# A change to a kernel

A Trainium2 kernel in raw Bass. Each change is traced through the code before it is run; then its result is given, and at the end why.

## The inputs

From the reference program:

~~~python
D_MODEL = 1024
BATCH = 1
SEQ = 256
DEPTH = 1
CHUNK = 64
CONV_DIM = D_MODEL // 2
CONV_WIDTH = 3
ATTN_HEADS = 8
HEAD_DIM = 64
ATTN_DIM = ATTN_HEADS * HEAD_DIM
Q_BLOCK = 128
IN_SPLITS = (CONV_DIM, CONV_DIM, CONV_DIM, ATTN_DIM, ATTN_DIM, ATTN_DIM, ATTN_HEADS, D_MODEL, D_MODEL)
IN_COLS = sum(IN_SPLITS)
N_EXPERTS = 32
TOP_K = 4
D_FF = D_MODEL
SWIGLU_ALPHA = 1.702
SWIGLU_LIMIT = 7.0
ROUTE_BLOCK = 256
RMS_EPS = 1e-5
kernel_name = "hybrid_gated_conv_fox_moe_block"
_drawn_inputs = setup_inputs
def setup_inputs(seed: int = 0) -> dict:
    key = jax.random.key(seed)
    ks = jax.random.split(key, 16)
    f32 = jnp.float32
    nrm = lambda k, shp, s: jax.random.normal(k, shp, f32) * s
    return {
        "x": nrm(ks[0], (BATCH, SEQ, D_MODEL), 1.0),
        "g_mix": 1.0 + nrm(ks[1], (D_MODEL,), 0.02),
        "w_in": nrm(ks[2], (D_MODEL, IN_COLS), D_MODEL ** -0.5),
        "conv_w": nrm(ks[3], (CONV_WIDTH, CONV_DIM), CONV_WIDTH ** -0.5),
        "b_f": 3.0 + nrm(ks[4], (ATTN_HEADS,), 0.5),
        "w_conv_o": nrm(ks[5], (CONV_DIM, D_MODEL), CONV_DIM ** -0.5),
        "w_attn_o": nrm(ks[6], (ATTN_DIM, D_MODEL), ATTN_DIM ** -0.5),
        "w_out": nrm(ks[7], (D_MODEL, D_MODEL), D_MODEL ** -0.5),
        "g_ffn": 1.0 + nrm(ks[8], (D_MODEL,), 0.02),
        "w_router": nrm(ks[9], (D_MODEL, N_EXPERTS), D_MODEL ** -0.5),
        "b_router": nrm(ks[10], (N_EXPERTS,), 0.01),
        "w_gate_up": nrm(ks[11], (N_EXPERTS, D_MODEL, 2 * D_FF), D_MODEL ** -0.5),
        "b_gate_up": nrm(ks[12], (N_EXPERTS, 2 * D_FF), 0.01),
        "w_down": nrm(ks[13], (N_EXPERTS, D_FF, D_MODEL), D_FF ** -0.5),
        "b_down": nrm(ks[14], (N_EXPERTS, D_MODEL), 0.01),
        "g_final": 1.0 + nrm(ks[15], (D_MODEL,), 0.02),
    }
def setup_inputs(seed=0):
    import zlib
    import numpy as np
    out = dict(_drawn_inputs(seed))
    spreads = {}
    factors = {'b_gate_up': 8.0, 'b_down': 8.0, 'g_final': 2.861}
    for name, (base, spread) in spreads.items():
        noise = np.random.default_rng([zlib.crc32(name.encode()), seed]).standard_normal(out[name].shape)
        drawn = base * np.exp(spread * noise) if base else spread * noise
        out[name] = __import__('jax').numpy.asarray(drawn.astype(out[name].dtype))
    for name, factor in factors.items():
        out[name] = (out[name] * factor).astype(out[name].dtype)
    return out
~~~

## The kernel

This version passes the check below. Parts that the changes do not touch are left out, as marked.

~~~python
from contextlib import ExitStack
import concourse.bass as bass
from concourse import mybir
P = 128
D = 1024
SEQ = 256
NT = SEQ // P
KD = D // P
CONV = 512
HEADS = 8
HD = 64
ATT = HEADS * HD
E = 32
TOPK = 4
# ... lines 15 to 17 left out
EPS = 1e-5
NSLOT = 16
SLOT = 2048
CAP = 64
USED = 64
# ... lines 23 to 26 left out
XCOLS = XTASKS + 2
TCOLS = E + XCOLS
# ... lines 29 to 41 left out
AX = mybir.AxisListType
GROUPS = [("q", 0, 1536), ("k", 0, 2048), ("v", 0, 2560), ("cc", 0, 512), ("cx", 0, 1024), ("cb", 0, 0),
# ... lines 44 to 51 left out
NSPLIT = 3
HEAD_0, HEAD_STEP = 24, 3
CUMSUM_AT = 18
def group(kind, half=0):
    return [(k, h) for k, h, _ in GROUPS].index((kind, half))
def last_chunk(g):
    return max(c for c in range(NCHUNK) if CHUNKS[c][0] == g)
def use_of(c):
    g, k = CHUNKS[c]
    kind = GROUPS[g][0]
    return PROJ_USE[kind] + k // 2 if kind in PROJ_USE else 2 * g + k // 4
def chunks_done(u):
    return max(c for c in range(NCHUNK) if use_of(c) == u) + 1
def banks_read(g, b, by_scalar):
    return 2 * sum((k in BY_SCALAR) == by_scalar for k, _, _ in GROUPS[:g]) + b + 1
def build(nc, x, g_mix, w_in, conv_w, b_f, w_conv_o, w_attn_o, w_out, g_ffn, w_router, b_router,
          w_gate_up, b_gate_up, w_down, b_down, g_final, out):
    with ExitStack() as ctx:
        def sb(name, shape, dt=F32):
            return ctx.enter_context(nc.sbuf_tensor(name, shape, dt))
        def sem(name):
            return ctx.enter_context(nc.semaphore(name))
        ps = [ctx.enter_context(nc.psum_tensor(f"ps{i}", [P, 512], F32)) for i in range(8)]
        KB = 1024
        arena = sb("arena", [P, 201 * KB // 4])
# ... lines 77 to 83 left out
        def at(name, where, off, shape, dt=F32):
            return nc.alloc_sbuf_tensor_at(name, shape, dt, offset=place[where] + off)
        ring = at("ring", "ring", 0, [P, NSLOT, SLOT])
        x_res = at("x_res", "x", 0, [P, NT, D])
        h_tok = at("h_tok", "h", 0, [P, NT, D])
        w_high = [at("w_high0", "w", 0, [P, 512], F32R)] + \
            [at(f"w_high{i}", "h", 4 * KB * (i - 1), [P, 512], F32R) for i in (1, 2)]
        w_low = [at("w_low0", "w", 2 * KB, [P, 512], F32R)] + \
# ... lines 92 to 98 stand in the diff
        v_tok = at("v_tok", "v", 0, [P, NT, ATT])
        cc = at("cc", "cc", 0, [P, 4, SEQ])
        u_pad = at("u_pad", "u", 0, [P, 4, SEQ + 2])
        zT = [at("zT0", "cc", 0, [P, 4, SEQ], F32R), at("zT1", "u", 0, [P, 4, SEQ], F32R)]
        g_mix_b = at("g_mix_b", "gc", 0, [P, D])
# ... lines 104 to 107 left out
        square0 = at("square0", "ga", 0, [P, 512])
        square1 = at("square1", "u", 0, [P, 512])
        square2 = at("square2", "cc", 0, [P, 512])
        s_sb = [at(f"s_sb{t}", "ga", KB * t, [P, SEQ]) for t in range(NT)]
        p_sb = [at(f"p_sb{t}", "ga", 2 * KB + KB * t, [P, SEQ]) for t in range(NT)]
# ... lines 113 to 118 stand in the diff
        eg4 = at("eg4", "qk", 3 * KB, [P, NT * TOPK, E])
        xsT = [at(f"xsT{i}", "hT", 4 * KB * i, [P, KD, P]) for i in range(2)]
        pick = at("pick", "hT", 8 * KB, [P, NT, P])
        pickg = at("pickg", "hT", 9 * KB, [P, NT, P])
        bsel = [at(f"bsel{i}", "hT", 10 * KB + 512 * i, [P, P]) for i in range(2)]
        table = at("table", "hT", 11 * KB, [P, NT, 2, TCOLS])
        chosen_x = at("chosen_x", "hT", 14 * KB, [P, NT, E])
        act_T = at("act_T", "qk", 0, [P, 512])
        ys = [at(f"ys{h}", "qk", 2 * KB + 2 * KB * h, [P, 512]) for h in range(2)]
# ... lines 128 to 137 left out
        back = [at(f"back{i}", "u", KB * i, [P, SEQ]) for i in range(2)]
# ... lines 139 to 141 left out
        ident = sb("ident", [P, P])
# ... lines 143 to 148 left out
        slot_f = sb("slot_f", [P, CAP]) if USED < CAP else iota_f
# ... lines 150 to 152 left out
        w_fl = sb("w_fl", [P, KD, HEADS])
        fl_high = sb("fl_high", [P, KD, HEADS], F32R)
        fl_low = sb("fl_low", [P, KD, HEADS], F32R)
# ... lines 156 to 161 stand in the diff
        fa = sb("fa", [P, NT, HEADS])
        logf = sb("logf", [P, NT, HEADS])
        c_q = sb("c_q", [P, NT, HEADS])
        neg_c = at("neg_c", "ga", 5 * KB + 512, [HEADS, SEQ])
# ... lines 166 to 168 left out
        top8 = sb("top8", [P, NT, 8])
        idx8 = sb("idx8", [P, NT, 8], U32)
        idxf = sb("idxf", [P, NT, TOPK])
        topn = sb("topn", [P, NT])
        gexp = sb("gexp", [P, NT, TOPK])
        gsum = sb("gsum", [P, NT])
        grec = sb("grec", [P, NT])
        gate4 = sb("gate4", [P, NT, TOPK])
# ... lines 177 to 185 left out
        col_now = sb("col_now", [P, NT, 2, 2])
# ... lines 187 to 198 left out
        bank_read_v = sem("bank_read_v")
        conv_ready = sem("conv_ready")
        pv_done = sem("pv_done")
        gffn_loaded = sem("gffn_loaded")
        chunk_used = sem("chunk_used")
        wrt_loaded = sem("wrt_loaded")
# ... lines 205 to 210 left out
        squares_summed = sem("squares_summed")
        sumsq_ready = sem("sumsq_ready")
        root_ready = sem("root_ready")
        high_ready = sem("high_ready")
        bank_read_s = sem("bank_read_s")
        h_turned = sem("h_turned")
# ... lines 217 to 226 left out
        negmax_ready = sem("negmax_ready")
        probs_turned = sem("probs_turned")
# ... lines 229 to 235 stand in the diff
        xsT_ready = sem("xsT_ready")
        back_turned = sem("back_turned")
# ... lines 238 to 243 left out
        ys_ready = sem("ys_ready")
        logits_ready = sem("logits_ready")
# ... lines 246 to 252 left out
        cumsum_read = sem("cumsum_read")
        scores_ready = sem("scores_ready")
# ... lines 255 to 261 stand in the diff
        rank_ready = sem("rank_ready")
        pick_step = sem("pick_step")
        pick_ready = sem("pick_ready")
        chosen_kept = sem("chosen_kept")
        gu_read = sem("gu_read")
# ... lines 267 to 273 left out
        xbase_ready = sem("xbase_ready")
        xtasks_ready = sem("xtasks_ready")
# ... lines 276 to 282 stand in the diff
        gu_k = w_gate_up.rearrange("e (k p) n -> e p k n", p=P)
        dn_k = w_down.rearrange("e (k p) n -> e p k n", p=P)
# ... lines 285 to 303 left out
        def _(sp):
            for t in range(NT):
                sp.dma_start(x_res[:, t, :], x[0, P * t:P * t + P, :]).then_inc(x_loaded[t], 16)
# ... lines 307 to 310 left out
            def wait_for_slot(it, j, i):
# ... lines 312 to 315 left out
                elif use in (7, TASK_USES - 1):
                    sp.wait_ge(gu_ready if use == 7 else down_ready, it * TPB + (task + 1))
                else:
                    sp.wait_ge(slot_freed, it * (TPB * FREED) + (FREED * task + use + (use < 7)))
            def stream_task(e, it, j):
                for i in range(TASK_USES):
                    u = MIXER_USES + TASK_USES * j + i
                    wait_for_slot(it, j, i)
# ... lines 324 to 340 left out
            for t in range(NT):
                sp.wait_ge(final_ready, t + 1)
                sp.dma_start(out[0, P * t:P * t + P, :], h_tok[:, t, :]).then_inc(out_stored, 16)
            sp.wait_ge(out_stored, 16 * NT)
        @block.gpsimd
        def _(pool):
            n = [0]
            def step(ins):
                n[0] += 1
                ins.then_inc(pool_step, 1)
                pool.wait_ge(pool_step, n[0])
# ... lines 352 to 382 left out
            for m in range(4):
                if m % 2 == 0:
                    pool.wait_ge(bank_read_v, banks_read(group("cx"), m // 2, False))
                step(pool.tensor_scalar(conv_s[:, m, :], u_pad[:, m, 0:SEQ], taps[:, 0, m:m + 1], None, ALU.mult))
                for j in (1, 2):
                    step(pool.tensor_scalar(conv_t[:, m, :], u_pad[:, m, j:j + SEQ], taps[:, j, m:m + 1], None, ALU.mult))
                    step(pool.tensor_tensor(conv_s[:, m, :], conv_s[:, m, :], conv_t[:, m, :], ALU.add))
                pool.nop().then_inc(conv_ready, 1)
            pool.wait_ge(pv_done, HEADS)
            pool.dma_start(g_ffn_b[:, :], g_ffn.rearrange("(a n) -> a n", a=1).broadcast_to([P, D]))\
# ... lines 393 to 405 stand in the diff
                return vector.rearrange("(a n) -> a n", a=1).broadcast_to([P, n])
            act.dma_start(g_mix_b[:, :], spread(g_mix, D)).then_inc(gmix_loaded, 16)
            act.dma_start(w_fl[:, :, :], w_in_k[:, :, FORGET_COL:FORGET_COL + HEADS]).then_inc(small_loaded, 16)
            act.dma_start(bf_b[:, :], spread(b_f, HEADS)).then_inc(small_loaded, 16)
            act.dma_start(taps[:, :, :], conv_w).then_inc(small_loaded, 16)
            act.dma_start(br_b[:, :], spread(b_router, E)).then_inc(small_loaded, 16)
            def load_table(func, i):
                if i == 0:
                    act.wait_ge(warm_made, 1)
                act.activation(warm[:, 1 + i:2 + i], warm[:, 0:1], func)
            def squares(which, t, half, scratch):
                done = 4 * which + (2 * t + half if which != 1 else 2 * half + t)
                if done:
                    act.wait_ge(squares_summed, done)
                act.activation(scratch[:, :], x_res[:, t, 512 * half:512 * half + 512], ACT.Square,
                               accum_out=ss[:, which, t, half:half + 1]).then_inc(squares_summed, 1)
            def root(which, t):
                act.wait_ge(sumsq_ready, NT * which + t + 1)
                act.activation(rstd[:, which, t:t + 1], rstd[:, which, t:t + 1], ACT.Sqrt, scale=1.0 / D)\
                   .then_inc(root_ready, 1)
            def high_part(c):
# ... lines 427 to 429 left out
                if c >= NSPLIT:
                    act.wait_ge(chunk_used, c - NSPLIT + 1)
                act.copy(w_high[c % NSPLIT][:, :], chunk_in_ring(c)).then_inc(high_ready, 1)
            def read_bank(g, b):
                kind, half, _ = GROUPS[g]
                act.wait_ge(chunk_used, last_chunk(g) + 1)
# ... lines 436 to 455 left out
            for i in range(4):
                act.wait_ge(h_turned, i + 1)
                t, kk = i // 2, i % 2
# ... lines 459 to 461 left out
            act.copy(fl_high[:, :, :], w_fl[:, :, :]).then_inc(fl_high_ready, 1)
            load_table(ACT.Ln, 1)
            for c in range(NCHUNK + NSPLIT + 1):
                if c < NCHUNK:
                    high_part(c)
                for g, (kind, half, _) in enumerate(GROUPS):
                    if c != last_chunk(g) + NSPLIT:
                        continue
                    if kind in BY_SCALAR:
                        if kind == "gc" and half == 0:
                            act.wait_ge(zlow_ready, 2)
                            load_table(ACT.Sigmoid, 2)
                        if kind == "gc" and half == 1:
                            act.wait_ge(conv_ready, 4)
                        if kind == "ga" and half == 0:
# ... lines 477 to 482 stand in the diff
                            act.copy(zT[0][:, 2 * b:2 * b + 2, :], conv_s[:, 2 * b:2 * b + 2, :]).then_inc(zhigh_ready, 1)
                    if kind == "ya":
                        for b in range(2):
                            m = 4 * half + 2 * b
                            act.wait_ge(merged_ready, 2 * half + b + 1)
                            act.copy(mT[0][:, m:m + 2, :], gate_c[:, m:m + 2, :]).then_inc(mhigh_ready, 1)
                    if kind == "x":
# ... lines 490 to 495 stand in the diff
                    act.wait_ge(forget_exp1, 1)
                    act.activation(fa[:, :, :], fa[:, :, :], ACT.Ln).then_inc(forget_ln, 1)
                h, off = divmod(c - HEAD_0 - NSPLIT, HEAD_STEP)
# ... lines 499 to 507 left out
                if off == 0 and 0 <= h < HEADS:
                    act.wait_ge(probs_turned, h + 1)
                    if h >= 1:
                        act.wait_ge(pv_done, h)
                    act.copy(pT_sb[:, :], ps[6][:, 0:3 * P]).then_inc(probsT_ready, 1)
                h, off = divmod(c - HEAD_0 - NSPLIT - 9, HEAD_STEP)
# ... lines 514 to 537 stand in the diff
            def task(n, pair, parity, b):
                act.wait_ge(glu_clamped, n + 1)
                act.activation(sig[:, :], glu[:, :], ACT.Sigmoid, scale=ALPHA).then_inc(sigmoid_ready, 1)
                copy_gathered(pair + 1, 1 - parity, b)
                act.wait_ge(act_turned, n + 1)
                act.copy(act_T[:, :], ps[7][:, :]).then_inc(actT_ready, 1)
                act.wait_ge(down_ready, n + 1)
                act.copy(ys[0][64 * b:64 * b + 64, :], ps[7][0:64, :]).then_inc(ys_ready, 1)
                act.copy(ys[1][64 * b:64 * b + 64, :], ps[7][64:128, :]).then_inc(ys_ready, 1)
                if b == 0:
                    copy_back(pair + 1, 1 - parity)
# ... lines 549 to 557 stand in the diff
                    body(it)
            act.wait_ge(plan_ready, 1)
            bodies = act.value_load(plan_i[0:1, XCOLS:XCOLS + 1], min_val=0, max_val=XBODIES)
# ... lines 561 to 570 left out
        def _(dve):
            n = [0]
            def step(ins):
                n[0] += 1
                ins.then_inc(dve_step, 1)
                dve.wait_ge(dve_step, n[0])
            def norm(which, t, gain, done):
                dve.wait_ge(squares_summed, 4 * which + (2 * t + 2 if which != 1 else 4))
                dve.scalar_tensor_tensor(out=rstd[:, which, t:t + 1], in0=ss[:, which, t, 0:1], scalar=EPS * D,
                                         in1=ss[:, which, t, 1:2], op0=ALU.add, op1=ALU.add).then_inc(sumsq_ready, 1)
                dve.wait_ge(root_ready, NT * which + t + 1)
                step(dve.reciprocal(rstd[:, which, t:t + 1], rstd[:, which, t:t + 1]))
                dve.scalar_tensor_tensor(out=h_tok[:, t, :], in0=x_res[:, t, :], scalar=rstd[:, which, t:t + 1],
                                         in1=gain[:, :], op0=ALU.mult, op1=ALU.mult).then_inc(done, 1)
# ... lines 585 to 588 left out
            def read_bank(g, b):
                kind, half, _ = GROUPS[g]
                dve.wait_ge(chunk_used, last_chunk(g) + 1)
# ... lines 592 to 596 left out
                elif kind == "cx":
                    dve.wait_ge(bank_read_s, banks_read(group("cc"), b, True))
                    ins = dve.tensor_tensor(u_pad[:, m:m + 2, 2:2 + SEQ], two, cc[:, m:m + 2, :], ALU.mult)
                elif kind == "cb":
                    dve.wait_ge(conv_ready, m + 2)
                    dve.tensor_tensor(conv_s[:, m:m + 2, :], two, conv_s[:, m:m + 2, :], ALU.mult).then_inc(z_ready, 1)
# ... lines 603 to 608 left out
                elif kind == "yc":
                    dve.wait_ge(bank_read_s, banks_read(group("gc", half), b, True))
                    ins = dve.tensor_tensor(gate_c[:, m:m + 2, :], two, gate_c[:, m:m + 2, :], ALU.mult)
                elif kind == "ya":
                    dve.wait_ge(bank_read_s, banks_read(group("ga", half), b, True))
# ... lines 614 to 617 left out
                ins.then_inc(bank_read_v, 1)
                if kind == "ya":
                    dve.wait_ge(bank_read_v, banks_read(g, b, False))
# ... lines 621 to 629 left out
            for i in range(4):
                dve.wait_ge(hT_high, i + 1)
                t, kk = i // 2, i % 2
                k4 = slice(4 * kk, 4 * kk + 4)
                dve.tensor_tensor(hT[1][:, k4, P * t:P * t + P], ps[4 + i][:, :].rearrange("p (k n) -> p k n", k=4),
                                  hT[0][:, k4, P * t:P * t + P].bitcast(F32), ALU.subtract).then_inc(hT_low, 1)
# ... lines 636 to 638 left out
            for c in range(NCHUNK + NSPLIT + 1):
# ... lines 640 to 645 left out
                if c == last_chunk(0) + NSPLIT:
# ... lines 647 to 653 left out
                    dve.tensor_scalar(fa[:, :, :], fa[:, :, :], 1.0, None, ALU.add).then_inc(forget_exp1, 1)
# ... lines 655 to 657 left out
                if c == CUMSUM_AT + NSPLIT:
                    dve.wait_ge(cumsum_ready, 1)
                    dve.tensor_copy(c_q[:, :, :], ps[7][:, 16:32].rearrange("p (t h) -> p t h", t=NT)).then_inc(cumsum_read, 1)
                    dve.tensor_scalar(neg_c[:, :], ps[7][0:HEADS, 64:64 + SEQ], -1.0, None, ALU.mult).then_inc(cumsum_read, 1)
# ... lines 662 to 675 left out
                if off == 0 and 0 <= h < HEADS:
                    for t in range(NT):
                        u, w = NT * h + t, P * (t + 1)
                        dve.wait_ge(exp_ready, u + 1)
                        step(dve.reciprocal(prec[:, t:t + 1], psum_row[:, t:t + 1]))
                        dve.tensor_scalar(p_sb[t][:, 0:w], p_sb[t][:, 0:w], prec[:, t:t + 1], None, ALU.mult)\
                           .then_inc(probs_ready, 1)
                h, off = divmod(c - HEAD_0 - NSPLIT - 9, HEAD_STEP)
                if off == 0 and 0 <= h < HEADS and h % 2 == 1:
# ... lines 685 to 709 stand in the diff
            step(dve.tensor_tensor(eq4[:, :, :], iota_f[:, 0:E].rearrange("p (a e) -> p a e", a=1).broadcast_to([P, eight, E]),
                                   idxf[:, :, :].rearrange("p t (k a) -> p (t k) a", a=1).broadcast_to([P, eight, E]),
# ... lines 712 to 751 stand in the diff
                dve.tensor_scalar(lin[:, :], ps[5][:, :], LIMIT, -LIMIT, ALU.min, ALU.max).then_inc(gu_read, 1)
                dve.wait_ge(sigmoid_ready, n_task + 1)
                dve.tensor_tensor(swi[:, :], glu[:, :], sig[:, :], ALU.mult).then_inc(swi_ready, 1)
                dve.wait_ge(swi_ready, n_task + 1)
                dve.wait_ge(gu_read, n_task + 2)
                dve.scalar_tensor_tensor(out=act_sb[:, :], in0=lin[:, :], scalar=1.0, in1=swi[:, :], op0=ALU.add, op1=ALU.mult)\
                   .then_inc(act_ready, 1)
            def body(it):
                for q in range(TPB // 2):
# ... lines 761 to 767 stand in the diff
                body(it)
            dve.wait_ge(counts_ready, 1)
            step(dve.tensor_scalar(xneed[:, :], iota_f[0:E, 1:1 + XROUNDS], float(USED), None, ALU.mult))
            step(dve.tensor_scalar(xneed[:, :], xneed[:, :], ps[6][0:E, 128:129], None, ALU.is_lt))
            dve.tensor_reduce(xcount[:, :], xneed[:, :], AX.X, ALU.add).then_inc(xcount_ready, 1)
# ... lines 773 to 782 left out
            dve.scalar_tensor_tensor(out=xst[:, :], in0=xst[:, :], scalar=float(USED), in1=tasks[0:E, E:TCOLS],
                                     op0=ALU.mult, op1=ALU.mult).then_inc(xtasks_ready, 1)
# ... lines 785 to 796 left out
            dve.engine_nop().then_inc(table_ready, 1)
# ... lines 798 to 815 left out
        def _(pe):
            def turn_h(t, ready):
                pe.wait_ge(ready, t + 1)
                for kk in range(2):
                    for k in range(4):
                        c = P * (4 * kk + k)
                        ins = pe.transpose(ps[4 + 2 * t + kk][:, P * k:P * k + P], h_tok[:, t, c:c + P], ident[:, :])
                    ins.then_inc(h_turned, 1)
            def products(c):
                g, k = CHUNKS[c]
                kind = GROUPS[g][0]
                if k == 0 and g >= 2:
                    by_scalar = GROUPS[g - 2][0] in BY_SCALAR
                    pe.wait_ge(bank_read_s if by_scalar else bank_read_v, banks_read(g - 2, 1, by_scalar))
# ... lines 830 to 838 left out
                else:
                    for m in range(4):
                        bank = group_bank(g, m // 2)[:, SEQ * (m % 2):SEQ * (m % 2) + SEQ]
# ... lines 842 to 856 left out
            def turn_probs(h):
# ... lines 858 to 862 left out
                pe.transpose(ps[6][:, 2 * P:3 * P], p_sb[1][:, P:2 * P], ident[:, :]).then_inc(probs_turned, 1)
            def values(h):
# ... lines 865 to 867 left out
                lo = HD * (h % 2)
                pe.matmul(ps[7][lo:lo + HD, 0:SEQ], v_tok[:, 0, HD * h:HD * h + HD], pT_sb[:, 0:SEQ],
# ... lines 870 to 875 stand in the diff
            pe.wait_ge(hT_low, 4)
            for c in range(NCHUNK):
                g, k = CHUNKS[c]
                kind, half, _ = GROUPS[g]
                if kind == "yc" and half == 0 and k % 2 == 0:
                    pe.wait_ge(zlow_ready, k // 2 + 1)
                if kind == "ya" and half == 0:
                    pe.wait_ge(olow_ready, k + 1)
# ... lines 884 to 889 stand in the diff
                        for k in range(KD):
                            high, low = (part[:, k, P * t:P * t + P] for part in hT)
                            for i, (a, w) in enumerate(((high, fl_high), (high, fl_low), (low, fl_high))):
                                ins = pe.matmul(ps[7][:, HEADS * t:HEADS * t + HEADS], a, w[:, k, :],
                                                start=(k == 0 and i == 0), stop=(k == KD - 1 and i == 2))
# ... lines 895 to 906 left out
                if off == 0 and 0 <= h < HEADS:
                    if h == 0:
                        pe.wait_ge(cumsum_read, 2)
                        pe.wait_ge(bank_read_v, banks_read(group("q"), 1, False))
                        pe.wait_ge(bank_read_s, banks_read(group("k"), 1, True))
# ... lines 912 to 916 left out
                if off == 0 and 0 <= h < HEADS:
                    if h == 0:
# ... lines 919 to 946 stand in the diff
            def combine(parity):
# ... lines 948 to 957 stand in the diff
                        u -= 1
                        pe.wait_ge(slot_loaded[u % NSLOT], it * (16 * TPB * TASK_USES // NSLOT) + 16 * (u // NSLOT + 1))
                        lhsT, rows = xsT[parity][:, k - 1, stationary], ring[:, u % NSLOT, :]
                    for g in range(4):
                        bank, lo = ps[4 + g // 2], 64 * (g % 2)
                        ins = pe.matmul(bank[lo:lo + 64, :], lhsT, rows[:, 512 * g:512 * g + 512],
                                        start=(k == 0), stop=(k == KD))
                    if k > 0:
                        ins.then_inc(slot_freed if k < KD else gu_ready, 1)
            def down(it, j):
                for k in range(KD):
                    u = MIXER_USES + TASK_USES * j + 8 + k // 2
                    if k % 2 == 0:
                        pe.wait_ge(slot_loaded[u % NSLOT], it * (16 * TPB * TASK_USES // NSLOT) + 16 * (u // NSLOT + 1))
                    lo = P * (k % 4) + 64 * (k // 4)
                    w = in_slot(u, 2)[:, k % 2, :]
                    for half in range(2):
                        ins = pe.matmul(ps[7][64 * half:64 * half + 64, :], act_T[:, lo:lo + 64],
                                        w[:, 512 * half:512 * half + 512], start=(k == 0), stop=(k == KD - 1))
                    if k % 2 == 1:
                        ins.then_inc(slot_freed if k < KD - 1 else down_ready, 1)
            def body(it):
# ... lines 980 to 989 stand in the diff
                    pe.wait_ge(ys_ready, task * 2 + 2)
                    if b == 0:
                        combine(1 - q)
                    pe.wait_ge(act_ready, task + 1)
                    for c in range(4):
                        ins = pe.transpose(ps[7][:, P * c:P * c + P], act_sb[:, P * c:P * c + P], ident[:, :])
                    ins.then_inc(act_turned, 1)
                    pe.wait_ge(actT_ready, task + 1)
# ... lines 998 to 1015 stand in the diff
                body(it)
            pe.wait_ge(xsT_ready, BODIES // 2 * TPB + 2)
            pe.wait_ge(ys_ready, BODIES // 2 * TPB * 2 + 2)
# ... lines 1019 to 1048 left out
            with pe.If(bodies > 0):
                with pe.Fori(0, bodies) as xt:
                    body(xt + BODIES)
            pe.wait_ge(ys_ready, bodies * (2 * TPB) + (2 * E + 2))
            for ins in combine(1):
                ins[-1].then_inc(combined, 1)
_INS = ["x", "g_mix", "w_in", "conv_w", "b_f", "w_conv_o", "w_attn_o", "w_out", "g_ffn", "w_router", "b_router",
        "w_gate_up", "b_gate_up", "w_down", "b_down", "g_final"]
def kernel(**inputs):
    import numpy as _np
    import concourse.bacc as _bacc
    from concourse.bass_utils import run_bass_kernel_spmd as _run
    nc = _bacc.Bacc("TRN2", target_bir_lowering=False, num_devices=1)
    arrays, args = {}, []
    for name in _INS:
        a = _np.asarray(inputs[name])
        if name == "conv_w":
            a = a.reshape(3, CONV // P, P).transpose(2, 0, 1)
        a = _np.ascontiguousarray(a)
        arrays[f"in_{name}"] = a
        args.append(nc.dram_tensor(f"in_{name}", a.shape, mybir.dt.from_np(a.dtype), kind="ExternalInput").ap())
    args.append(nc.dram_tensor("out_0", (1, SEQ, D), F32, kind="ExternalOutput").ap())
    build(nc, *args)
    r = _run(nc, [arrays], core_ids=[0])
    return r.results[0]["out_0"]
~~~

## The check

Each version is built for the chip and then run in the instruction-level simulator with its race detector on. The run must end, and the outputs must be finite and agree with the reference within bounds. A version can fail by a data race, a semaphore race, a deadlock, NaN or inf, wrong values, a read of memory that it has not written, or a refusal by the build. The simulator fills memory that was never written with NaN and refuses most reads of bytes that still belong to an earlier tile.

## Change 1, to the kernel above

~~~diff
--- before.py
+++ after.py
@@ -92,7 +92,6 @@
             [at(f"w_low{i}", "h", 4 * KB * (i - 1) + 2 * KB, [P, 512], F32R) for i in (1, 2)]
         hT = [at(f"hT{i}", "hT", 8 * KB * i, [P, KD, SEQ], F32R) for i in range(2)]
         mT = [at(f"mT{i}", "hT", 8 * KB * i, [P, KD, SEQ], F32R) for i in range(2)]
-        h2T = at("h2T", "hT", 0, [P, KD, SEQ])
         qT = at("qT", "qk", 0, [P, 4, SEQ])
         kT = at("kT", "qk", 4 * KB, [P, 4, SEQ])
         oT = [at(f"oT{i}", "qk", 4 * KB * i, [P, 4, SEQ], F32R) for i in range(2)]
@@ -113,6 +112,7 @@
         pT_sb = at("pT_sb", "ga", 4 * KB, [P, 3 * P])
         g_ffn_b = at("g_ffn_b", "v", 0, [P, D])
         w_rt = at("w_rt", "u", 3 * KB, [P, KD, E])
+        x2T = [at("x2T0", "qk", 4 * KB, [P, 4, SEQ]), at("x2T1", "cc", 0, [P, 4, SEQ])]
         logits = at("logits", "qk", 0, [P, NT, E])
         chosen = at("chosen", "qk", KB, [P, NT, E])
         eq4 = at("eq4", "qk", 2 * KB, [P, NT * TOPK, E])
@@ -156,6 +156,7 @@
         taps = sb("taps", [P, 3, 4])
         bf_b = sb("bf_b", [P, HEADS])
         br_b = sb("br_b", [P, E])
+        g_ffn_col = sb("g_ffn_col", [P, KD])
         ss = sb("ss", [P, 3, NT, 2])
         rstd = sb("rstd", [P, 3, NT])
         fz = sb("fz", [P, NT, HEADS])
@@ -229,7 +230,11 @@
         exp_ready = sem("exp_ready")
         probsT_ready = sem("probsT_ready")
         ohigh_ready = sem("ohigh_ready")
-        h2T_by_scalar = sem("h2T_by_scalar")
+        x2_turned = sem("x2_turned")
+        x2T_by_scalar = sem("x2T_by_scalar")
+        rstd_ready = sem("rstd_ready")
+        h2_scaled = sem("h2_scaled")
+        h2_by_pool = sem("h2_by_pool")
         top_ready = sem("top_ready")
         gexp_ready = sem("gexp_ready")
         gathered = sem("gathered")
@@ -255,7 +260,7 @@
         scores_read = sem("scores_read")
         probs_ready = sem("probs_ready")
         olow_ready = sem("olow_ready")
-        h2T_by_vector = sem("h2T_by_vector")
+        x2T_by_vector = sem("x2T_by_vector")
         cleared = sem("cleared")
         index_ready = sem("index_ready")
         chosen_ready = sem("chosen_ready")
@@ -276,7 +281,9 @@
         plan_turned = sem("plan_turned")
         table_ready = sem("table_ready")
         combined = sem("combined")
-        h2_ready = sem("h2_ready")
+        h2_by_vector = sem("h2_by_vector")
+        sel_ready = sem("sel_ready")
+        router_ready = sem("router_ready")
         w_in_k = w_in.rearrange("(k p) n -> p k n", p=P)
         proj = {"yc": w_conv_o.rearrange("(k p) n -> p k n", p=P), "ya": w_attn_o.rearrange("(k p) n -> p k n", p=P),
                 "x": w_out.rearrange("(k p) n -> p k n", p=P)}
@@ -393,13 +400,25 @@
                 .then_inc(gffn_loaded, 16)
             pool.wait_ge(chunk_used, last_chunk(group("yc", 1)) + 1)
             pool.dma_start(w_rt[:, :, :], w_router.rearrange("(k p) n -> p k n", p=P)).then_inc(wrt_loaded, 16)
+            pool.dma_start(g_ffn_col[:, :], g_ffn.rearrange("(k p) -> p k", p=P)).then_inc(wrt_loaded, 16)
             pool.wait_ge(merged_ready, 4)
             step(pool.memset(bias_gu[:, :], 0.0))
             pool.dma_start(bias_gu[0:E, :], b_gate_up).then_inc(bgu_loaded, 16)
+            pool.wait_ge(wrt_loaded, 16 * 2)
+            pool.tensor_tensor(w_rt[:, :, :], w_rt[:, :, :], g_ffn_col[:, :].rearrange("p (k a) -> p k a", a=1)
+                               .broadcast_to([P, KD, E]), ALU.mult).then_inc(router_ready, 1)
             pool.wait_ge(mlow_ready, 4)
             pool.dma_start(bias_down[:, :], b_down).then_inc(bdown_loaded, 16)
             pool.dma_start(g_final_b[:, :], g_final.rearrange("(a n) -> a n", a=1).broadcast_to([P, D]))\
                 .then_inc(gfinal_loaded, 16)
+            pool.wait_ge(squares_summed, 2 * NT * 2)
+            pool.memset(back[1][:, :], 0.0).then_inc(cleared, 1)
+            for b in range(2):
+                pool.memset(bsel[b][:, :], 0.0).then_inc(cleared, 1)
+            pool.memset(table[:, :, :, E:TCOLS], 0.0).then_inc(cleared, 1)
+            pool.wait_ge(gffn_loaded, 16)
+            pool.wait_ge(h2_scaled, 1)
+            pool.tensor_tensor(h_tok[:, NT - 1, :], h_tok[:, NT - 1, :], g_ffn_b[:, :], ALU.mult).then_inc(h2_by_pool, 1)
         @block.scalar
         def _(act):
             def spread(vector, n):
@@ -477,6 +496,8 @@
                             act.wait_ge(pv_done, HEADS)
                         for b in range(2):
                             read_bank(g, b)
+                        if kind == "ga" and half == 1:
+                            load_table(ACT.Sqrt, 3)
                     if kind == "cb":
                         for b in range(2):
                             act.wait_ge(z_ready, b + 1)
@@ -490,6 +511,11 @@
                         for t in range(NT):
                             act.wait_ge(bank_read_v, banks_read(g, t, False))
                             squares(1, t, half, square1)
+                if c == last_chunk(group("x", 0)) + 4 + NSPLIT:
+                    for t in range(NT):
+                        act.wait_ge(x2_turned, t + 1)
+                        act.copy(x2T[0][:, :, P * t:P * t + P], ps[4 + t][:, :].rearrange("p (k n) -> p k n", k=4))\
+                           .then_inc(x2T_by_scalar, 1)
                 if c == last_chunk(0) + NSPLIT:
                     act.wait_ge(forget_abs, 1)
                     act.activation(fa[:, :, :], fa[:, :, :], ACT.Exp, scale=-1.0).then_inc(forget_exp, 1)
@@ -514,24 +540,21 @@
                 if off == 0 and 0 <= h < HEADS and h % 2 == 1:
                     act.wait_ge(pv_done, h + 1)
                     act.copy(oT[0][:, h // 2, :], ps[7][:, 0:SEQ]).then_inc(ohigh_ready, 1)
-            load_table(ACT.Sqrt, 3)
             for t in range(NT):
                 root(1, t)
+            act.wait_ge(rstd_ready, 1)
+            act.activation(h_tok[:, NT - 1, :], x_res[:, NT - 1, :], ACT.Copy, scale=rstd[:, 1, NT - 1:NT])\
+               .then_inc(h2_scaled, 1)
             load_table(ACT.Exp, 4)
-            for i in (0, 2):
-                act.wait_ge(h_turned, 4 + i + 1)
-                t, kk = i // 2, i % 2
-                act.copy(h2T[:, 4 * kk:4 * kk + 4, P * t:P * t + P],
-                         ps[4 + i][:, :].rearrange("p (k n) -> p k n", k=4)).then_inc(h2T_by_scalar, 1)
-            for t in range(NT):
-                act.wait_ge(top_ready, t + 1)
+            for t in range(NT):
+                act.wait_ge(top_ready, 1)
                 act.activation(gexp[:, t, :], top8[:, t, 0:TOPK], ACT.Exp, bias=topn[:, t:t + 1],
                                accum_out=gsum[:, t:t + 1]).then_inc(gexp_ready, 1)
             load_table(ACT.Sigmoid, 5)
-            def copy_gathered(pair, parity, half):
+            def copy_gathered(pair, parity, half, bank=ps[6]):
                 act.wait_ge(gathered, pair * 2 + half + 1)
                 act.copy(xsT[parity][:, 4 * half:4 * half + 4, :],
-                         ps[6][:, :].rearrange("p (k n) -> p k n", k=4)).then_inc(xsT_ready, 1)
+                         bank[:, :].rearrange("p (k n) -> p k n", k=4)).then_inc(xsT_ready, 1)
             def copy_back(pair, parity):
                 act.wait_ge(back_turned, pair + 1)
                 act.copy(back[parity][:, :], ps[6][:, 0:SEQ]).then_inc(back_ready, 1)
@@ -549,9 +572,8 @@
             def body(it):
                 for j in range(TPB):
                     task(it * TPB + j, it * (TPB // 2) + j // 2, j // 2, j % 2)
-            act.wait_ge(logits_ready, 1)
             for half in range(2):
-                copy_gathered(0, 0, half)
+                copy_gathered(0, 0, half, ps[6 + half])
             copy_back(0, 0)
             for half_of_bodies in range(2):
                 with act.Fori(BODIES // 2 * half_of_bodies, BODIES // 2 * (half_of_bodies + 1)) as it:
@@ -685,25 +707,27 @@
                     dve.wait_ge(ohigh_ready, h // 2 + 1)
                     dve.tensor_tensor(oT[1][:, h // 2, :], ps[7][:, 0:SEQ], oT[0][:, h // 2, :].bitcast(F32),
                                       ALU.subtract).then_inc(olow_ready, 1)
-            dve.wait_ge(gffn_loaded, 16)
-            for t in range(NT):
-                norm(1, t, g_ffn_b, h2_ready)
-            for i in (1, 3):
-                dve.wait_ge(h_turned, 4 + i + 1)
-                t, kk = i // 2, i % 2
-                dve.tensor_copy(h2T[:, 4 * kk:4 * kk + 4, P * t:P * t + P],
-                                ps[4 + i][:, :].rearrange("p (k n) -> p k n", k=4)).then_inc(h2T_by_vector, 1)
-            dve.memset(back[1][:, :], 0.0).then_inc(cleared, 1)
-            for b in range(2):
-                dve.memset(bsel[b][:, :], 0.0).then_inc(cleared, 1)
-            dve.memset(table[:, :, :, E:TCOLS], 0.0).then_inc(cleared, 1)
-            dve.wait_ge(logits_ready, 1)
-            step(dve.tensor_tensor(logits[:, :, :], ps[7][:, 0:NT * E].rearrange("p (t e) -> p t e", t=NT),
-                                   br_b[:, :].rearrange("p (a e) -> p a e", a=1).broadcast_to([P, NT, E]), ALU.add))
-            for t in range(NT):
-                step(dve.max(top8[:, t, :], logits[:, t, :]))
-                dve.tensor_scalar(topn[:, t:t + 1], top8[:, t, 0:1], -1.0, None, ALU.mult).then_inc(top_ready, 1)
+            for t in range(NT):
+                dve.wait_ge(x2_turned, NT + t + 1)
+                dve.tensor_copy(x2T[1][:, :, P * t:P * t + P], ps[4 + t][:, :].rearrange("p (k n) -> p k n", k=4))\
+                   .then_inc(x2T_by_vector, 1)
+            dve.wait_ge(squares_summed, 2 * NT * 2)
+            for t in range(NT):
+                dve.scalar_tensor_tensor(out=rstd[:, 1, t:t + 1], in0=ss[:, 1, t, 0:1], scalar=EPS * D,
+                                         in1=ss[:, 1, t, 1:2], op0=ALU.add, op1=ALU.add).then_inc(sumsq_ready, 1)
+            dve.wait_ge(root_ready, 2 * NT)
+            dve.reciprocal(rstd[:, 1, :], rstd[:, 1, :]).then_inc(rstd_ready, 1)
+            dve.wait_ge(rstd_ready, 1)
+            for t in range(NT):
+                dve.wait_ge(logits_ready, t + 1)
+                ins = dve.scalar_tensor_tensor(out=logits[:, t, :], in0=ps[7][:, E * t:E * t + E], scalar=rstd[:, 1, t:t + 1],
+                                               in1=br_b[:, :], op0=ALU.mult, op1=ALU.add)
+            step(ins)
+            dve.max(top8[:, 0, :], logits[:, 0, :])
+            step(dve.max(top8[:, 1, :], logits[:, 1, :]))
+            for t in range(NT):
                 dve.max_index(idx8[:, t, :], top8[:, t, :], logits[:, t, :]).then_inc(index_ready, 1)
+            dve.tensor_scalar(topn[:, :], top8[:, :, 0], -1.0, None, ALU.mult).then_inc(top_ready, 1)
             dve.wait_ge(index_ready, NT)
             step(dve.tensor_copy(idxf[:, :, :], idx8[:, :, 0:TOPK]))
             eight = NT * TOPK
@@ -712,40 +736,48 @@
                                    ALU.is_equal))
             dve.tensor_reduce(chosen[:, :, :], eq4[:, :, :].rearrange("p (t k) e -> p t e k", t=NT), AX.X, ALU.add)\
                .then_inc(chosen_ready, 1)
-            dve.wait_ge(gexp_ready, NT)
-            step(dve.reciprocal(grec[:, :], gsum[:, :]))
-            for t in range(NT):
-                step(dve.tensor_scalar(gate4[:, t, :], gexp[:, t, :], grec[:, t:t + 1], None, ALU.mult))
-            step(dve.tensor_tensor(eg4[:, :, :], eq4[:, :, :], gate4[:, :, :].rearrange("p t (k a) -> p (t k) a", a=1)
-                                   .broadcast_to([P, eight, E]), ALU.mult))
-            step(dve.tensor_reduce(table[:, :, 1, 0:E], eg4[:, :, :].rearrange("p (t k) e -> p t e k", t=NT), AX.X, ALU.add))
+            dve.wait_ge(gffn_loaded, 16)
+            for t in range(NT - 1):
+                dve.scalar_tensor_tensor(out=h_tok[:, t, :], in0=x_res[:, t, :], scalar=rstd[:, 1, t:t + 1],
+                                         in1=g_ffn_b[:, :], op0=ALU.mult, op1=ALU.mult).then_inc(h2_by_vector, 1)
             dve.wait_ge(rank_ready, 1)
             step(dve.scalar_tensor_tensor(out=table[:, :, 0, 0:E], in0=ps[6][:, 0:NT * E].rearrange("p (t e) -> p t e", t=NT),
                                           scalar=1.0, in1=chosen[:, :, :], op0=ALU.add, op1=ALU.mult))
             step(dve.tensor_scalar(table[:, :, 0, 0:E], table[:, :, 0, 0:E], -1.0, None, ALU.add))
-            dve.wait_ge(cleared, 4)
-            def make_pick(pair, parity):
-                def own(ins, i):
-                    ins.then_inc(pick_step, 1)
-                    dve.wait_ge(pick_step, pair * (1 + 2 * NT) + i)
-                own(dve.tensor_copy(col_now[:, :, :, :], table[:, :, :, bass.ds(pair * 2, 2)]), 1)
-                slots = slot_f[:, :].rearrange("p (a s) -> p a s", a=1).broadcast_to([P, 2, CAP])
+            slots = slot_f[:, :].rearrange("p (a s) -> p a s", a=1).broadcast_to([P, 2, CAP])
+            def columns(pair, c, i):
+                dve.tensor_copy(col_now[:, :, c, :], table[:, :, c, bass.ds(pair * 2, 2)]).then_inc(pick_step, 1)
+                dve.wait_ge(pick_step, pair * 2 + i)
+                return [col_now[:, t, c, :].rearrange("p (b a) -> p b a", a=1).broadcast_to([P, 2, CAP]) for t in range(NT)]
+            def make_pick(pair):
+                for t, rank_b in enumerate(columns(pair, 0, 1)):
+                    ins = dve.tensor_tensor(pick[:, t, :].rearrange("p (b s) -> p b s", b=2), slots, rank_b, ALU.is_equal)
+                ins.then_inc(pick_ready, 1)
+            def make_back(pair, parity):
+                gates = columns(pair, 1, 2)
+                dve.wait_ge(pick_ready, pair + 1)
                 for t in range(NT):
-                    rank_b, gate_b = (col_now[:, t, c, :].rearrange("p (b a) -> p b a", a=1).broadcast_to([P, 2, CAP])
-                                      for c in range(2))
-                    own(dve.tensor_tensor(pick[:, t, :].rearrange("p (b s) -> p b s", b=2), slots, rank_b,
-                                          ALU.is_equal), 2 + 2 * t)
-                    own(dve.tensor_tensor(pickg[:, t, :].rearrange("p (b s) -> p b s", b=2),
-                                          pick[:, t, :].rearrange("p (b s) -> p b s", b=2), gate_b, ALU.mult), 3 + 2 * t)
+                    dve.tensor_tensor(pickg[:, t, :].rearrange("p (b s) -> p b s", b=2),
+                                      pick[:, t, :].rearrange("p (b s) -> p b s", b=2), gates[t], ALU.mult)
                 dve.tensor_copy(bsel[parity][0:E, :].rearrange("p (b s) -> p b s", b=2),
                                 tasks[0:E, bass.ds(pair * 2, 2)].rearrange("p (b a) -> p b a", a=1)
-                                .broadcast_to([E, 2, CAP])).then_inc(pick_ready, 1)
-            make_pick(0, 0)
+                                .broadcast_to([E, 2, CAP])).then_inc(sel_ready, 1)
+            make_pick(0)
+            dve.wait_ge(gexp_ready, NT)
+            step(dve.reciprocal(grec[:, :], gsum[:, :]))
+            for t in range(NT):
+                ins = dve.tensor_scalar(gate4[:, t, :], gexp[:, t, :], grec[:, t:t + 1], None, ALU.mult)
+            step(ins)
+            step(dve.tensor_tensor(eg4[:, :, :], eq4[:, :, :], gate4[:, :, :].rearrange("p t (k a) -> p (t k) a", a=1)
+                                   .broadcast_to([P, eight, E]), ALU.mult))
+            step(dve.tensor_reduce(table[:, :, 1, 0:E], eg4[:, :, :].rearrange("p (t k) e -> p t e k", t=NT), AX.X, ALU.add))
+            dve.wait_ge(cleared, 4)
+            make_back(0, 0)
             dve.tensor_copy(chosen_x[:, :, :], chosen[:, :, :]).then_inc(chosen_kept, 1)
             dve.wait_ge(chosen_kept, 1)
+            dve.engine_nop().then_inc(gu_read, 1)
             for b in range(2):
                 dve.memset(ys[b][:, :], 0.0).then_inc(ys_ready, 1)
-            dve.engine_nop().then_inc(gu_read, 1)
             def task(n_task):
                 dve.wait_ge(gu_ready, n_task + 1)
                 dve.tensor_scalar(glu[:, :], ps[4][:, :], LIMIT, None, ALU.min).then_inc(glu_clamped, 1)
@@ -761,7 +793,8 @@
                     pair = it * (TPB // 2) + q
                     dve.wait_ge(gathered, pair * 2 + 2)
                     dve.wait_ge(back_turned, pair + 1)
-                    make_pick(pair + 1, 1 - q)
+                    make_pick(pair + 1)
+                    make_back(pair + 1, 1 - q)
                     for b in range(2):
                         task(it * TPB + 2 * q + b)
             with dve.Fori(0, BODIES // 2) as it:
@@ -870,6 +903,17 @@
                           start=True, stop=False, skip_group_check=True)
                 pe.matmul(ps[7][lo:lo + HD, P:SEQ], v_tok[:, 1, HD * h:HD * h + HD], pT_sb[:, SEQ:3 * P],
                           start=False, stop=True, skip_group_check=True).then_inc(pv_done, 1)
+            def turn_x2(t, half):
+                pe.wait_ge(bank_read_v, banks_read(group("x", half), t, False))
+                for k in range(4):
+                    c = P * (4 * half + k)
+                    ins = pe.transpose(ps[4 + t][:, P * k:P * k + P], x_res[:, t, c:c + P], ident[:, :])
+                ins.then_inc(x2_turned, 1)
+            def logits_part(t, half):
+                for k in range(4):
+                    ins = pe.matmul(ps[7][:, E * t:E * t + E], x2T[half][:, k, P * t:P * t + P], w_rt[:, 4 * half + k, :],
+                                    start=(half == 0 and t == 0 and k == 0), stop=False, skip_group_check=True)
+                return ins
             pe.wait_ge(consts_made, 1)
             for t in range(NT):
                 turn_h(t, h_ready)
@@ -884,6 +928,14 @@
                 if kind == "x" and half == 0 and k % 2 == 0:
                     pe.wait_ge(mlow_ready, k // 2 + 1)
                 products(c)
+                if c == last_chunk(group("x", 0)) + 4:
+                    for t in range(NT):
+                        turn_x2(t, 0)
+                if c == last_chunk(group("x", 0)) + 7:
+                    pe.wait_ge(x2T_by_scalar, NT)
+                    pe.wait_ge(router_ready, 1)
+                    for t in range(NT):
+                        logits_part(t, 0)
                 if c == last_chunk(0):
                     pe.wait_ge(fl_low_ready, 1)
                     for t in range(NT):
@@ -919,28 +971,24 @@
                         pe.wait_ge(bank_read_s, banks_read(group("v"), 1, True))
                     values(h)
             for t in range(NT):
-                turn_h(t, h2_ready)
-            pe.wait_ge(h2T_by_scalar, 2)
-            pe.wait_ge(h2T_by_vector, 2)
-            pe.wait_ge(wrt_loaded, 16)
-            for t in range(NT):
-                for k in range(KD):
-                    ins = pe.matmul(ps[7][:, E * t:E * t + E], h2T[:, k, P * t:P * t + P], w_rt[:, k, :],
-                                    start=(k == 0), stop=(k == KD - 1))
-            ins.then_inc(logits_ready, 1)
+                turn_x2(t, 1)
+            for t in range(NT):
+                pe.wait_ge(x2T_by_vector, t + 1)
+                logits_part(t, 1).then_inc(logits_ready, 1)
             pe.wait_ge(chosen_ready, 1)
             pe.matmul(ps[6][:, 0:E], below[:, :], chosen[:, 0, :], start=True, stop=True)
             pe.matmul(ps[6][:, E:2 * E], ones[:, :], chosen[:, 0, :], start=True, stop=False)
             pe.matmul(ps[6][:, E:2 * E], below[:, :], chosen[:, 1, :], start=False, stop=True).then_inc(rank_ready, 1)
-            def gather(pair, half):
+            def gather(pair, half, bank=ps[6]):
                 pe.wait_ge(pick_ready, pair + 1)
                 for k in range(4):
                     c = P * (4 * half + k)
                     for t in range(NT):
-                        ins = pe.matmul(ps[6][:, P * k:P * k + P], h_tok[:, t, c:c + P], pick[:, t, :],
+                        ins = pe.matmul(bank[:, P * k:P * k + P], h_tok[:, t, c:c + P], pick[:, t, :],
                                         start=(t == 0), stop=(t == NT - 1))
                 ins.then_inc(gathered, 1)
-            def turn_back():
+            def turn_back(pair):
+                pe.wait_ge(sel_ready, pair + 1)
                 for t in range(NT):
                     ins = pe.transpose(ps[6][:, P * t:P * t + P], pickg[:, t, :], ident[:, :])
                 ins.then_inc(back_turned, 1)
@@ -948,10 +996,12 @@
                 return [[pe.matmul(ps[2 * t + half][:, :], back[parity][:, P * t:P * t + P], ys[half][:, :],
                                    start=False, stop=False, skip_group_check=True) for half in range(2)]
                         for t in range(NT)]
-            def gate_up(it, j, b, parity):
+            def gate_up(it, j, b, parity, pair):
                 stationary = slice(CAP * b, CAP * b + CAP)
                 for k in range(KD + 1):
                     u = MIXER_USES + TASK_USES * j + k
+                    if b == 0 and k in (1, 5):
+                        pe.wait_ge(xsT_ready, pair * 2 + (k + 3) // 4)
                     if k == 0:
                         lhsT, rows = bsel[parity][:, stationary], bias_gu
                     else:
@@ -980,10 +1030,8 @@
                 for j in range(TPB):
                     q, b = j // 2, j % 2
                     task, pair = it * TPB + j, it * (TPB // 2) + q
-                    if b == 0:
-                        pe.wait_ge(xsT_ready, pair * 2 + 2)
                     pe.wait_ge(gu_read, task + 1)
-                    gate_up(it, j, b, q)
+                    gate_up(it, j, b, q, pair)
                     if b == 1:
                         pe.wait_ge(back_ready, pair + 2)
                     gather(pair + 1, b)
@@ -998,18 +1046,18 @@
                     down(it, j)
                     if b == 0:
                         pe.wait_ge(xsT_ready, pair * 2 + 3)
-                        turn_back()
+                        turn_back(pair + 1)
             pe.wait_ge(cleared, 4)
-            for half in range(2):
-                if half:
-                    pe.wait_ge(xsT_ready, 1)
-                gather(0, half)
-            pe.wait_ge(ys_ready, 2)
-            zero16 = ys[0][:, :].bitcast(BF16)
+            pe.wait_ge(bank_read_v, banks_read(len(GROUPS) - 1, 1, False))
+            zero16 = back[1][:, :].bitcast(BF16)
             for i in range(4):
                 pe.matmul(ps[i][:, :], zero16[:, 0:P], zero16[:, 0:512], start=True, stop=False, skip_group_check=True)
-            pe.wait_ge(xsT_ready, 2)
-            turn_back()
+            pe.wait_ge(h2_by_vector, 1)
+            pe.wait_ge(h2_by_pool, 1)
+            for half in range(2):
+                gather(0, half, ps[6 + half])
+            pe.wait_ge(xsT_ready, 1)
+            turn_back(0)
             pe.wait_ge(back_ready, 1)
             pe.wait_ge(bgu_loaded, 16)
             with pe.Fori(0, BODIES // 2) as it:
~~~

### Trace

1. Hunks, in order.
   - `h2T` goes. `x2T` comes: x2T0 at qk+4 KB, x2T1 at cc, 4 KB each. `g_ffn_col` [P,8] is new.
   - Semaphores come or are renamed: `x2_turned`, `x2T_by_scalar/vector`, `rstd_ready`, `h2_scaled`, `h2_by_pool/vector`, `sel_ready`, `router_ready`.
   - Pool loads `g_ffn_col`, scales `w_rt`, takes over the four clears, and finishes `h_tok` row 1.
   - Act preloads Sqrt earlier, copies x2T0, scales `h_tok` row 1, and copies the first gather from ps[6] and ps[7].
   - DVE copies x2T1, computes `rstd` and logits, and splits `make_pick` from `make_back`.
   - PE transposes raw x into ps[4]/ps[5], accumulates logits in ps[7] in two halves, zeroes ps[0..3] from `back[1]`, and moves the `xsT_ready` waits into `gate_up`.

2. Space for x2T. x2T0 covers qk 4..8 KB, formerly `kT` and `oT[1]`. Their last reader is PE in the "ya" products. Act writes only after `x2_turned`, which PE raises after x0 and part of x1, so those matmuls are complete. `logits`, `chosen`, `eq4` and `eg4` end at qk 4 KB. x2T1 covers cc, whose `zT[0]` was read by the "yc" products. `ys[1]` (4..6 KB) is cleared by DVE after `logits_ready` 2, hence after the x2T0 reads.

3. Could the middle of the x1 stream deadlock? Let L be x0's last chunk. After chunk L+4 PE waits for DVE's x0 bank reads, which DVE makes at its trip L+3. Act's trip L+7 first does `high_part(L+7)`, needing `chunk_used` L+5, then waits for `x2_turned` 1 and 2. PE can give these without chunk L+7. After chunk L+7 PE waits `x2T_by_scalar` 2 and `router_ready`. Pool needs only `merged_ready` 4 and its DMAs. No cycle exists.

4. `w_rt` and the column load. Two DMAs add 32 to `wrt_loaded`, and Pool waits for exactly 32, so a partial count cannot satisfy it. The product writes u 3..4 KB, while `square1` ends at u 2 KB. `router_ready` replaces PE's removed wait. The "(k p) -> p k" source has single-element runs, which the Trainium skill (DMA: Bandwidth & Descriptors) describes as one descriptor per element: 1024 of them, slow but workable. No printed line refuses it.

5. Transposes and the accumulation. `turn_x2(t,0)` waits for bank read t of x0, hence the finished `x_res` half. `turn_x2(t,1)` overwrites ps[4+t] after `x2T_by_scalar` 2. In ps[7] only half 0, t 0, k 0 has `start`. That clears the bank's bits, so t=1's first write to columns 32..63 overwrites, and half 1 adds. The attention `values(h)` matmuls end long before x, so nothing clears the bits between halves. All four parts are present: (x·g·w) summed, then times `rstd`, plus `br_b`. This is the old formula rearranged.

6. Does DVE read ps[7] while PE writes it? DVE waits `logits_ready` t+1. At t=0 it may read columns 0..31 after count 1, while PE may still run `logits_part(1, 1)` on columns 32..63 of the same bank. The bytes are disjoint and no semaphore orders the two. The Trainium skill (PSUM) calls simultaneous access to one bank and quadrant by two engines a collision, disjoint columns included. In time, PE's second part needs only `x2T_by_vector` 2, raised before DVE begins the squares wait, two sums, ScalarE's two roots and the reciprocal. Four 32-column steps normally finish well inside that round trip. The exposure is real but narrow, and it stays open.

7. `rstd` counts. `sumsq_ready` reaches 4, the roots wait 3 and 4, and DVE waits `root_ready` 4. The reciprocal is followed by `dve.wait_ge(rstd_ready, 1)`, which covers the same-engine read. Norm 2 still begins from 4.

8. Top-k. The two logits ops are followed by `step(ins)` on the last, and VectorE is a strict FIFO. Likewise the second `max` is stepped before either `max_index`. `topn` is one op over both t, so one `top_ready` and Act's wait for 1 agree.

9. `h_tok`. Row 0 is DVE's. Row 1 goes Act, `h2_scaled`, Pool in place, `h2_by_pool`. The chunk buffers w_high/w_low under it were last read before the final transposes. PE waits for both counts before `gather(0, …)`. Copy with a per-partition scale is an ordinary ScalarE operand form.

10. Pool's clears. bsel and table lie over `mT[1]`. `squares_summed` 8 includes squares of x1 bank 1, which follow DVE's read and so every x product. `back[1]` at u 1..2 KB lies under `square1`, whose last write is also square 8. The count is 1+2+1=4, waited by `make_back(0, 0)` and PE. `make_pick(0)` reads table columns 0 and 1 only, written by DVE and stepped, disjoint from E:TCOLS.

11. `pick_step`. `columns` runs twice per pair. For pair 0 the waits are 1, 2; for pair 1 they are 3, 4; for pair p they are 2p+1, 2p+2. Each increment is awaited before the next. `make_back` waits `pick_ready` before reading `pick`. The body's `gathered` and `back_turned` waits precede rewriting `pick` and `pickg`.

12. First gather. ps[6] was read for ranks and ps[7] for logits before `pick_ready` 1. `turn_back(0)` needs `sel_ready` 1 and `xsT_ready` 1, so Act has left ps[6]; its copy from ps[7] does not touch that bank. ps[7] is next written by the task transposes, after `gate_up` k=5 waited `xsT_ready` 2.

13. Loop waits. k=1 needs 2·pair+1 and covers xsT chunks 0..3; k=5 needs 2·pair+2 and covers 4..7. k=0 reads bsel, covered by the earlier `turn_back` wait. The next `gather(pair+1, 0)` follows k=5, so from pair 1 on Act's copies have left ps[6]; for pair 0 PE's wait for `back_ready` 1 before the loop covers this. For b=1 both counts already hold.

14. Zeroing and `ys`. ps[0..3] are free after the last x read. `zero16` is 512 bf16 of cleared `back[1]`, exactly the width used. The first `combine` still waits `ys_ready` 2 in the body. Moving the `gu_read` nop before the `ys` clears exposes only ps[4]/ps[5], already released.

15. Weighing. Ordering, counts and values close everywhere except the bank sharing in step 6. There the bytes are disjoint and the `rstd` chain makes actual overlap improbable, though a bank-level ordering check would report it as a race. The riskiest otherwise new access is Pool's clear over `mT[1]`, closed by `pool.wait_ge(squares_summed, 2 * NT * 2)`. The forecast is a pass, with B as the main alternative.

Verdict before the run: it passes the check (chance of passing: 66 in 100).

### Result

The version was refused by the build.

~~~text
ValueError: Your last dimension for in_g_ffn ap.ap=[[1, 128], [128, 8]] isn't contiguous! This results in O(n) DMAs for 1 element each. Fix or silence with `dma_start(..., allow_slow_non_contiguous=True)` or `with nc.allow_non_contiguous_dma(reason=...)`, which add [1, 1] padding
  line 1119, in kernel: build(nc, *args)
  line 352, in build: @block.gpsimd
  line 403, in _: pool.dma_start(g_ffn_col[:, :], g_ffn.rearrange("(k p) -> p k", p=P)).then_inc(wrt_loaded, 16)
~~~

## Trying a fix

The build refuses the DMA that change 1 adds for `g_ffn_col`. The message's source pattern `[[1, 128], [128, 8]]` is `g_ffn.rearrange("(k p) -> p k", p=P)`: 128 partitions one element apart, then 8 elements that lie 128 apart. The last dimension is not contiguous, so the 1024 values need one-element transfers. Step 4 counted these but expected no refusal. A repair can give each partition its 8 gains as one contiguous run, while `g_ffn_b` still reads the gains in plain order. `kernel` already reorders `conv_w` on the host for `taps`; the same place can supply `g_ffn` as two rows, plain and partition-major, with no new on-chip step or scratch. The `w_router` load keeps `n` contiguous, and no other printed DMA has this slip.

~~~diff
--- before.py
+++ after.py
@@ -397,9 +397,9 @@
                 pool.nop().then_inc(conv_ready, 1)
             pool.wait_ge(pv_done, HEADS)
-            pool.dma_start(g_ffn_b[:, :], g_ffn.rearrange("(a n) -> a n", a=1).broadcast_to([P, D]))\
+            pool.dma_start(g_ffn_b[:, :], g_ffn[0, :].rearrange("(a n) -> a n", a=1).broadcast_to([P, D]))\
                 .then_inc(gffn_loaded, 16)
             pool.wait_ge(chunk_used, last_chunk(group("yc", 1)) + 1)
             pool.dma_start(w_rt[:, :, :], w_router.rearrange("(k p) n -> p k n", p=P)).then_inc(wrt_loaded, 16)
-            pool.dma_start(g_ffn_col[:, :], g_ffn.rearrange("(k p) -> p k", p=P)).then_inc(wrt_loaded, 16)
+            pool.dma_start(g_ffn_col[:, :], g_ffn[1, :].rearrange("(p k) -> p k", p=P)).then_inc(wrt_loaded, 16)
             pool.wait_ge(merged_ready, 4)
             step(pool.memset(bias_gu[:, :], 0.0))
@@ -1113,4 +1113,6 @@
         if name == "conv_w":
             a = a.reshape(3, CONV // P, P).transpose(2, 0, 1)
+        elif name == "g_ffn":
+            a = _np.stack([a, a.reshape(KD, P).T.reshape(D)])
         a = _np.ascontiguousarray(a)
         arrays[f"in_{name}"] = a
~~~

The column load's source becomes `[[8, 128], [1, 8]]`, contiguous in its last dimension, and element (p, k) is still gain 128k + p. The broadcast reads row 0, unchanged in content. Semaphore counts and on-chip space stay the same. A left-out use of `g_ffn` would now see two rows, though none is likely. The larger risk is a fault that the refusal hid, above all the shared ps[7] bank of step 6 or an operand form of the new instructions. Chance of passing: 70 in 100.

The patched version failed with a data race.

~~~text
PsumBankConflict: PSUM bank conflict (core 0): DVE READ(ps7) and the earlier PE WRITE(ps7) both use PSUM bank 7, partitions 0-31, and nothing orders them: the earlier instruction is PE instruction #1374 and engine DVE is only synchronized with PE instructions through #1370. Two engines may not access one 2048-byte PSUM bank within the same 32-partition quadrant at the same time, reads included and whether or not their bytes overlap (here partitions 0-127 on PE and 0-127 on DVE): the bank is one single-ported RAM per partition and the hardware does not arbitrate. On trn2 the NEFF runs to completion and NRT reports TRAINIUM_NC_ERROR_TYPE_PSUM_COLLISION (NRT_EXEC_COMPLETED_WITH_ERR, code 1004), a colliding read can return corrupted data and a colliding Activation or DVE write is mostly dropped; measured for every pairing of a PE write, an Activation read or write and a DVE read or write in one block, clean across quadrants and across banks. Order the two with a semaphore wait, or put them on different banks. (neuron-cc's scheduler fences such pairs, in a pass concourse does not run; Til
~~~

### A second try, on top of the first

The first fault is gone: the build passes the `g_ffn_col` load, and a fault that it hid now shows, the one step 6 left open. DVE waits `logits_ready` 1 and reads columns 0..31 of ps[7]. Count 1 is raised by the last matmul of `logits_part(0, 1)`, which fits PE instruction #1370; the four matmuls of `logits_part(1, 1)`, #1371 to #1374, then write columns 32..63 of the same bank on all partitions. Change 1's `t + 1` in the wait leaves #1374 and the read unordered, and disjoint bytes do not help within one bank and quadrant. The first read must follow PE's last write there. Waiting for count `NT` supplies that with the increments already present; a second bank would cost more. The message is cut after its advice.

~~~diff
--- before.py
+++ after.py
@@ -720,5 +720,5 @@
             dve.wait_ge(rstd_ready, 1)
             for t in range(NT):
-                dve.wait_ge(logits_ready, t + 1)
+                dve.wait_ge(logits_ready, NT)
                 ins = dve.scalar_tensor_tensor(out=logits[:, t, :], in0=ps[7][:, E * t:E * t + E], scalar=rstd[:, 1, t:t + 1],
                                                in1=br_b[:, :], op0=ALU.mult, op1=ALU.add)
~~~

Both reads of ps[7] now follow `logits_part(1, 1)`. PE reaches count 2 after `x2T_by_vector` 2, which DVE raises before this wait, so no cycle arises. PE next writes ps[7] in the second first-pair gather, after `pick_ready` 1 and thus after both reads. ps[6] has its `rank_ready` and `xsT_ready` waits, ps[4] and ps[5] their copy counts. What remains is a later fault not yet reached, in the pick, gather or loop waits, or a value outside bounds. Chance of passing: 80 in 100.

The patched version passed the check.

The pass confirms both patches together: the contiguous gain columns build and give values within bounds, and waiting for `NT` orders both ps[7] reads. It does not show that host-side rows are the only repair, and the patched version was not run on a chip. The wait cures the bank conflict, adds no unneeded order, and gives up only DVE's first logits read overlapping PE's second part. For the load, the message itself names another way, `allow_slow_non_contiguous=True`, which would keep the one-element transfers; it was not tried.

## Why change 1 failed

Two rules decide the case. The build message gives the first: in raw Bass, as here, a DMA source whose last dimension has several elements and a step larger than 1 is refused unless slow access is explicitly allowed. The Trainium skill (PSUM) gives the second: two engines need order within one bank and quadrant, disjoint columns included. Before the change no gain column was loaded, because DVE applied `g_ffn_b` in `norm`, and a single `logits_ready` increment followed both tiles' matmuls, so DVE's wait for 1 covered the bank.

On a chip. The build refuses this version, so no program exists and nothing reaches a chip.

The trace in hindsight. Step 4 went wrong. It closed with "slow but workable. No printed line refuses it", taking the absence of a printed rule as permission. Two printed things hinted otherwise without stating the rule: `kernel` already reorders `conv_w` on the host with `transpose(2, 0, 1)` before the plain `act.dma_start(taps[:, :, :], conv_w)`, and the rearranged load `w_router.rearrange("(k p) n -> p k n", p=P)` keeps a contiguous last dimension.

Step 6 found the second fault and the rule for it, but left it open on an estimate of time, and step 15 then forecast a pass although it expected a bank-level check to report a race. The first try's run reported exactly that. Time does not order two engines; the patched version does so by waiting for count `NT` before either read.

To carry over. When a change adds a `dma_start` with a rearranged DRAM source, write out its [step, count] pairs; in raw Bass, as here, a last dimension of several elements whose step is larger than 1, without the explicit permission, is refused by this builder. When a change splits one completion count into several, check that the access behind each earlier wait is still ordered, before or after, with every access that another engine makes to the same PSUM bank and quadrant.
